# A change to a kernel

A Trainium2 kernel in Tile. Each change is traced through the code before it is run; then its result is given, and at the end why.

## The reference

~~~python
import math
import jax, jax.numpy as jnp
from jax import lax
import numpy as np
D_MODEL = 1024
BATCH = 1
SEQ = 1024
DEPTH = 1
D_SSM = D_MODEL
SSM_GROUP = 16
N_GROUPS = D_SSM // SSM_GROUP
STATE = 64
N_DIR = 2
DT_MIN = 1e-3
DT_MAX = 1e-1
D_CONV = D_MODEL
CONV_W = 3
EPS = 1e-6
SPLIT_SIZES = (D_SSM, D_SSM, D_CONV, D_CONV, D_CONV, D_CONV, D_MODEL, D_MODEL)
D_IN_PROJ = sum(SPLIT_SIZES)
kernel_name = "hybrid_s5_shortconv_gated_block"
def rmsnorm(x, g):
    xf = x.astype(jnp.float32)
    xf = xf * lax.rsqrt(jnp.mean(xf * xf, axis=-1, keepdims=True) + EPS)
    return (xf * g.astype(jnp.float32)).astype(x.dtype)
def cmul(ar, ai, br, bi):
    return ar * br - ai * bi, ar * bi + ai * br
def s5_scan(u, lam_re, lam_im, log_dt, b_re, b_im, c_re, c_im, reverse):
    lam_re = lam_re.astype(jnp.float32)
    lam_im = lam_im.astype(jnp.float32)
    dt = jnp.exp(log_dt.astype(jnp.float32))[:, None]
    mag = jnp.exp(lam_re * dt)
    ab_re, ab_im = mag * jnp.cos(lam_im * dt), mag * jnp.sin(lam_im * dt)
    den = lam_re * lam_re + lam_im * lam_im
    nr, ni = ab_re - 1.0, ab_im
    coef_re = (nr * lam_re + ni * lam_im) / den
    coef_im = (ni * lam_re - nr * lam_im) / den
    bb_re, bb_im = cmul(coef_re[..., None], coef_im[..., None],
                        b_re.astype(jnp.float32), b_im.astype(jnp.float32))
    bu_re = jnp.einsum('blgh,gph->blgp', u, bb_re)
    bu_im = jnp.einsum('blgh,gph->blgp', u, bb_im)
    a_re = jnp.broadcast_to(ab_re, bu_re.shape)
    a_im = jnp.broadcast_to(ab_im, bu_re.shape)
    def combine(e1, e2):
        a1r, a1i, b1r, b1i = e1
        a2r, a2i, b2r, b2i = e2
        ar, ai = cmul(a2r, a2i, a1r, a1i)
        tr, ti = cmul(a2r, a2i, b1r, b1i)
        return ar, ai, tr + b2r, ti + b2i
    _, _, s_re, s_im = lax.associative_scan(combine, (a_re, a_im, bu_re, bu_im),
                                            axis=1, reverse=reverse)
    return (jnp.einsum('blgp,ghp->blgh', s_re, c_re.astype(jnp.float32))
            - jnp.einsum('blgp,ghp->blgh', s_im, c_im.astype(jnp.float32)))
def setup_inputs(seed: int = 0) -> dict:
    key = jax.random.key(seed)
    ks = jax.random.split(key, 20)
    f32 = jnp.float32
    x = jax.random.normal(ks[0], (BATCH, SEQ, D_MODEL), f32)
    norm_g = 1.0 + 0.02 * jax.random.normal(ks[1], (DEPTH, D_MODEL), f32)
    w_in = jax.random.normal(ks[2], (DEPTH, D_MODEL, D_IN_PROJ), f32) * D_MODEL ** -0.5
    n = jnp.arange(STATE, dtype=f32)
    lam_re = -0.5 + 0.01 * jax.random.normal(ks[3], (DEPTH, N_DIR, N_GROUPS, STATE), f32)
    lam_im = math.pi * n + 0.01 * jax.random.normal(ks[4], (DEPTH, N_DIR, N_GROUPS, STATE), f32)
    log_dt = jax.random.uniform(ks[5], (DEPTH, N_DIR, N_GROUPS), f32,
                                minval=math.log(DT_MIN), maxval=math.log(DT_MAX))
    b_scale = (2.0 * SSM_GROUP) ** -0.5
    c_scale = (2.0 * STATE) ** -0.5
    ssm_b_re = jax.random.normal(ks[6], (DEPTH, N_DIR, N_GROUPS, STATE, SSM_GROUP), f32) * b_scale
    ssm_b_im = jax.random.normal(ks[7], (DEPTH, N_DIR, N_GROUPS, STATE, SSM_GROUP), f32) * b_scale
    ssm_c_re = jax.random.normal(ks[8], (DEPTH, N_DIR, N_GROUPS, SSM_GROUP, STATE), f32) * c_scale
    ssm_c_im = jax.random.normal(ks[9], (DEPTH, N_DIR, N_GROUPS, SSM_GROUP, STATE), f32) * c_scale
    ssm_d = jax.random.normal(ks[10], (DEPTH, D_SSM), f32)
    w_glu = jax.random.normal(ks[11], (DEPTH, D_SSM, D_SSM), f32) * D_SSM ** -0.5
    conv_w = jax.random.normal(ks[12], (DEPTH, CONV_W, D_CONV), f32) * CONV_W ** -0.5
    conv_b = 0.01 * jax.random.normal(ks[13], (DEPTH, D_CONV), f32)
    w_branch_a = jax.random.normal(ks[14], (DEPTH, D_SSM, D_MODEL), f32) * D_SSM ** -0.5
    w_branch_b = jax.random.normal(ks[15], (DEPTH, D_CONV, D_MODEL), f32) * D_CONV ** -0.5
    w_out = jax.random.normal(ks[16], (DEPTH, D_MODEL, D_MODEL), f32) * D_MODEL ** -0.5
    final_g = 1.0 + 0.02 * jax.random.normal(ks[17], (D_MODEL,), f32)
    return {"x": x, "norm_g": norm_g, "w_in": w_in, "lam_re": lam_re, "lam_im": lam_im,
            "log_dt": log_dt, "ssm_b_re": ssm_b_re, "ssm_b_im": ssm_b_im,
            "ssm_c_re": ssm_c_re, "ssm_c_im": ssm_c_im, "ssm_d": ssm_d, "w_glu": w_glu,
            "conv_w": conv_w, "conv_b": conv_b, "w_branch_a": w_branch_a,
            "w_branch_b": w_branch_b, "w_out": w_out, "final_g": final_g}
def reference(x, norm_g, w_in, lam_re, lam_im, log_dt, ssm_b_re, ssm_b_im, ssm_c_re,
              ssm_c_im, ssm_d, w_glu, conv_w, conv_b, w_branch_a, w_branch_b, w_out,
              final_g):
    B, L, _ = x.shape
    split_idx = [int(i) for i in np.cumsum(np.array(SPLIT_SIZES))[:-1]]
    h = x
    for layer in range(DEPTH):
        xn = rmsnorm(h, norm_g[layer])
        proj = jnp.einsum('bld,de->ble', xn, w_in[layer])
        u, z_a, v, b_g, c_g, z_b, g_a, g_b = jnp.split(proj, split_idx, axis=-1)
        uf = u.astype(jnp.float32).reshape(B, L, N_GROUPS, SSM_GROUP)
        y = ssm_d[layer].astype(jnp.float32).reshape(N_GROUPS, SSM_GROUP) * uf
        for d in range(N_DIR):
            y = y + s5_scan(uf, lam_re[layer, d], lam_im[layer, d], log_dt[layer, d],
                            ssm_b_re[layer, d], ssm_b_im[layer, d],
                            ssm_c_re[layer, d], ssm_c_im[layer, d], reverse=(d == 1))
        y = jax.nn.gelu(y.reshape(B, L, D_SSM).astype(x.dtype))
        y = y * jax.nn.sigmoid(jnp.einsum('ble,ef->blf', y, w_glu[layer]))
        y_a = y * jax.nn.silu(z_a)
        cv = c_g * v
        pad = (CONV_W - 1) // 2
        cvp = jnp.pad(cv, ((0, 0), (pad, CONV_W - 1 - pad), (0, 0)))
        conv = conv_b[layer]
        for k in range(CONV_W):
            conv = conv + cvp[:, k:k + L] * conv_w[layer, k]
        y_b = b_g * conv * jax.nn.silu(z_b)
        o_a = jnp.einsum('ble,ed->bld', y_a, w_branch_a[layer])
        o_b = jnp.einsum('ble,ed->bld', y_b, w_branch_b[layer])
        merged = jax.nn.sigmoid(g_a) * o_a + jax.nn.sigmoid(g_b) * o_b
        h = h + jnp.einsum('bld,de->ble', merged, w_out[layer])
    return rmsnorm(h, final_g)
_drawn_inputs = setup_inputs
def setup_inputs(seed=0):
    import zlib
    import numpy as np
    out = dict(_drawn_inputs(seed))
    spreads = {}
    factors = {'norm_g': 4.155,
     'lam_re': 64.0,
     'lam_im': 47.576,
     'log_dt': 48.744,
     'ssm_b_re': 64.0,
     'ssm_b_im': 64.0,
     'ssm_c_re': 64.0,
     'ssm_c_im': 64.0,
     'conv_b': 64.0,
     'final_g': 23.699,
     'w_glu': 9.451}
    for name, (base, spread) in spreads.items():
        noise = np.random.default_rng([zlib.crc32(name.encode()), seed]).standard_normal(out[name].shape)
        drawn = base * np.exp(spread * noise) if base else spread * noise
        out[name] = __import__('jax').numpy.asarray(drawn.astype(out[name].dtype))
    for name, factor in factors.items():
        out[name] = (out[name] * factor).astype(out[name].dtype)
    return out
~~~

## The kernel

This version passes the check below. Parts that the changes do not touch are left out, as marked.

~~~python
import math
from contextlib import ExitStack
import concourse.bass as bass
import concourse.tile as tile
from concourse import mybir
from concourse.masks import make_identity
from concourse._compat import with_exitstack
F32 = mybir.dt.float32
F32R = mybir.dt.float32r
I32 = mybir.dt.int32
BF16 = mybir.dt.bfloat16
AF = mybir.ActivationFunctionType
ALU = mybir.AluOpType
PSUM = bass.MemoryType.PSUM
DRAM = bass.MemoryType.DRAM
EPS = 1e-6
NB = 4
MANUAL = {mybir.EngineType.DVE, mybir.EngineType.PE}
LOG2E = 1.4426950408889634
LN2_HI = 0.693359375
LN2_LO = -2.1219444005469057e-4
MAGIC = 12582912.0
def _pieces(x, n, bits=8):
    out = []
    for i in range(n):
        if i == n - 1:
            out.append(x)
            break
        e = math.frexp(x)[1]
        q = 2.0 ** (e - bits)
        p = math.trunc(x / q) * q
        out.append(p)
        x -= p
    return out
PIO2 = _pieces(math.pi / 2, 4) + [0.0]
PIO2[4] = 0.0
def bcast(ap, axis, n):
    shape = list(ap.shape)
    shape.insert(axis, n)
    return ap.unsqueeze(axis).to_broadcast(shape)
@with_exitstack
def block_kernel(
# ... lines 43 to 46 left out
):
    nc = tc.nc
    V, S, G = nc.vector, nc.scalar, nc.gpsimd
    P = 128
    D = 1024
    K = D // P
    T = 8
    NG = 64
    H = 16
    NQ = 4
    GQ = NG // NQ
    L = 8
    NL = P // L
    x_t = x[0].rearrange("(c t) d -> t c d", t=T)
    out_t = out[0].rearrange("(c t) d -> t c d", t=T)
    const = ctx.enter_context(tc.tile_pool(name="const", bufs=1))
    xnp = ctx.enter_context(tc.tile_pool(name="xnp", bufs=1))
    wp = ctx.enter_context(tc.tile_pool(name="wp", bufs=2))
    tp = ctx.enter_context(tc.tile_pool(name="tp", bufs=5))
    dram = ctx.enter_context(tc.tile_pool(name="dram", bufs=1, space=DRAM))
    mmp = ctx.enter_context(tc.tile_pool(name="mmp", bufs=4 - NB // 2, space=PSUM))
    bgp = ctx.enter_context(tc.tile_pool(name="bgp", bufs=NB, space=PSUM))
    def t4(name):
        return tp.tile([P, D], F32, tag="t4", name=name)
    def bank(name):
        return bgp.tile([P, 512], F32, tag="bg", name=name)
    def mm_tile(name):
        return mmp.tile([P, D], F32, tag="mm", name=name)
    def dtile(name, shape):
        return dram.tile(shape, F32, tag=name, name=name)
    ud = [dtile(f"ud{i}", [P, D]) for i in range(K)]
    yd = [dtile(f"yd{i}", [P, D]) for i in range(K)]
    ybd = [dtile(f"ybd{i}", [P, D]) for i in range(K)]
    bd = dtile("bd", [H, NG * 2 * P])
    pw = dtile("pw", [T, NG * 2 * P])
    zsd = [dtile(f"zsd{i}", [P, D]) for i in range(K)]
    zbd = [dtile(f"zbd{i}", [P, D]) for i in range(K)]
    ctd = dtile("ctd", [P, NG // 4 * 192])
    acd = dtile("acd", [P, NQ * L * 4 * GQ])
    gbd = [dtile(f"gbd{i}", [P, D]) for i in range(K)]
    gad = [dtile(f"gad{i}", [P, D]) for i in range(K)]
    ygd = [dtile(f"ygd{i}", [P, D]) for i in range(K)]
    ident = const.tile([P, P], F32, tag="ident", name="ident")
    make_identity(nc, ident)
    mhalf = const.tile([P, 1], F32, tag="mhalf", name="mhalf")
    G.memset(mhalf, -0.5)
    def load_w(w, name):
        raw = wp.tile([P, K, P], F32, tag="wraw", name=f"wr_{name}")
        nc.sync.dma_start(out=raw, in_=w.rearrange("(k p) e -> p k e", p=P))
        hi = wp.tile([P, K, P], F32R, tag="whi", name=f"wh_{name}")
        lo = wp.tile([P, K, P], F32R, tag="wlo", name=f"wl_{name}")
        S.copy(out=hi, in_=raw)
        V.tensor_tensor(out=lo, in0=raw, in1=hi.bitcast(F32), op=ALU.subtract)
        return hi, lo
    def product(w, rhi, rlo, name, by_half=False, w_pair=None, ks=tuple(range(K))):
        whi, wlo = w_pair or load_w(w, name)
        ps = mm_tile(f"ps_{name}")
        matmuls(ps, (whi, wlo), rhi, rlo, ks, by_half, ks[0], ks[-1])
        return ps
    def matmuls(ps, w, rhi, rlo, ks, by_half=False, first=0, last=K - 1):
        pairs = ((w[0], rhi), (w[0], rlo), (w[1], rhi))
        seq = [(k, i, h) for k in ks for i in range(3) for h in range(2)]
        if by_half:
            seq.sort(key=lambda s: s[2])
        for k, i, h in seq:
            l, r = pairs[i]
            nc.tensor.matmul(
                out=ps[:, 512 * h:512 * h + 512],
                lhsT=l[:, k, :],
                rhs=r[k][h] if isinstance(r[k], tuple) else r[k][:, 512 * h:512 * h + 512],
                start=(k == first and i == 0),
                stop=(k == last and i == 2),
            )
    def rstd(ss, pool, name, tagp):
        ms = pool.tile([P, 1], F32, tag=f"{tagp}ms", name=f"ms_{name}")
        V.tensor_scalar(out=ms, in0=ss, scalar1=1.0 / D, scalar2=EPS, op0=ALU.mult, op1=ALU.add)
        r0 = pool.tile([P, 1], F32, tag=f"{tagp}r0", name=f"r0_{name}")
        G.tensor_tensor(out=r0, in0=ms, in1=mhalf, op=ALU.pow)
        q = pool.tile([P, 1], F32, tag=f"{tagp}q", name=f"q_{name}")
        V.tensor_scalar(out=q, in0=r0, scalar1=r0, scalar2=ms, op0=ALU.mult, op1=ALU.mult)
        r1 = pool.tile([P, 1], F32, tag=f"{tagp}r", name=f"r_{name}")
        V.tensor_scalar(out=r1, in0=q, scalar1=-0.5, scalar2=1.5, op0=ALU.mult, op1=ALU.add)
        return r0, r1
    tabs = ctx.enter_context(ExitStack())
    tabp = tabs.enter_context(tc.tile_pool(name="tabp", bufs=1))
    Bt = tabp.tile([P, 2, NG + 1, H], F32, tag="Bt", name="Bt")
    Dk = tabp.tile([P, H], F32, tag="Dk", name="Dk")
    mask = tabp.tile([P, H], F32, tag="mask", name="mask")
    xnh = [xnp.tile([P, D], F32R, tag=f"A0_{k}", name=f"xnh{k}") for k in range(K)]
    xnl = [xnp.tile([P, D], F32R, tag=f"A1_{k}", name=f"xnl{k}") for k in range(K)]
    with ExitStack() as st:
        xp = st.enter_context(tc.tile_pool(name="xp", bufs=3))
        pp = st.enter_context(tc.tile_pool(name="pp", bufs=1))
        rows = pp.tile([40, P], F32, tag="rows", name="rows")
        xts = []
        for t in range(T):
            xt = t4(f"x{t}") if t < 5 else xp.tile([P, D], F32, tag="x", name=f"x{t}")
            xts.append(xt)
        ucol = lambda i: w_in[0][:, P * i:P * i + P]
        nc.sync.dma_start(out=xts[0], in_=x_t[0])
        nc.sync.dma_start(out=xts[1], in_=x_t[1])
# ... lines 148 to 156 left out
        cols = const.tile([P, 40], F32, tag="cols", name="cols")
        cps = bank("cps")
        nc.tensor.transpose(cps[:, 0:40], rows, ident[0:40, 0:40])
        S.copy(out=cols, in_=cps[:, 0:40])
        def normalise(t):
            junk = xp.tile([P, D], BF16, tag="junk", name=f"junk{t}", bufs=2)
            ss = xp.tile([P, 1], F32, tag="ss", name=f"ss{t}")
            S.activation(out=junk, in_=xts[t], func=AF.Square, accum_out=ss)
            r0, r1 = rstd(ss, xp, f"x{t}", "x")
            V.tensor_scalar(out=xts[t], in0=xts[t], scalar1=r0, scalar2=r1, op0=ALU.mult, op1=ALU.mult)
        def turn(ps, t, k):
            o = (t % 4) * P
            nc.tensor.transpose(ps[:, o:o + P], xts[t][:, P * k:P * k + P], ident)
        def keep(ps, h, k):
            hs = slice(512 * h, 512 * h + 512)
            S.activation(out=xnh[k][:, hs], in_=ps, func=AF.Copy, scale=cols[:, k:k + 1])
            V.scalar_tensor_tensor(out=xnl[k][:, hs], in0=ps, scalar=cols[:, k:k + 1],
                                   in1=xnh[k][:, hs].bitcast(F32), op0=ALU.mult, op1=ALU.subtract)
        pst = [bank(f"xt0_{k}") for k in range(NB)]
# ... lines 176 to 182 left out
        for k in range(6):
            keep(pst[k], 0, k)
        for k in (6, 7):
            b_ = bank(f"xt0_{k}")
            for t in range(4):
                turn(b_, t, k)
            keep(b_, 0, k)
        for t in range(4, T):
            normalise(t)
        for kg in range(0, K, NB):
# ... lines 193 to 196 left out
            for k in pst:
                keep(pst[k], 1, k)
        def project_u(i):
            ps = product(ucol(i), xnh, xnl, f"u{i}", by_half=(i < 2), w_pair=w_ahead.get(i))
            us = t4(f"us{i}")
            S.copy(out=us, in_=ps)
            nc.sync.dma_start(out=ud[i], in_=us)
        project_u(0)
        project_u(1)
        def small(name, dt=F32, n=P):
            return pp.tile([NG, n], dt, tag=name, name=name)
# ... lines 208 to 213 left out
        for ri, (b, c) in enumerate(((ssm_b_re, ssm_c_re), (ssm_b_im, ssm_c_im))):
            bt = pp.tile([NG, 2, NG, H], F32, tag=f"braw{ri}", name=f"braw{ri}")
            nc.sync.dma_start(out=bt.rearrange("g d p h -> g d (p h)"), in_=b[0].rearrange("d g p h -> g d (p h)"))
            braw.append(bt)
            ct = pp.tile([P, K, 2, NG], F32, tag=f"craw{ri}", name=f"craw{ri}")
            for d in range(2):
                nc.sync.dma_start(
                    out=ct[:, :, d, :],
                    in_=c[0, d].rearrange("(a g) h p -> (g h) a p", a=K))
            craw.append(ct)
        dpad = pp.tile([H, 4, 32], F32, tag="dpad", name="dpad")
        G.memset(dpad, 0.0)
        nc.sync.dma_start(out=dpad[:, :, 0:H], in_=ssm_d[0].rearrange("(q j h) -> q j h", j=4, h=H))
        def ts2(o, i, s1, s2, op0, op1):
            V.tensor_scalar(out=o, in0=i, scalar1=s1, scalar2=s2, op0=op0, op1=op1)
        def tt(o, a, b, op):
            V.tensor_tensor(out=o, in0=a, in1=b, op=op)
        def stt(o, a, s, b, op0, op1):
            V.scalar_tensor_tensor(out=o, in0=a, scalar=s, in1=b, op0=op0, op1=op1)
        def exp_of(xin, n, tg):
            xc, kk, r, pl = (small(f"{tg}{q}", n=n) for q in ("xc", "kk", "r", "pl"))
            e2 = small(f"{tg}e2", dt=I32, n=n)
            ts2(xc, xin, -200.0, 200.0, ALU.max, ALU.min)
            ts2(kk, xc, LOG2E, MAGIC, ALU.mult, ALU.add)
            ts2(kk, kk, MAGIC, -127.0, ALU.subtract, ALU.max)
            ts2(kk, kk, 128.0, 0.0, ALU.min, ALU.add)
            stt(r, kk, -LN2_HI, xc, ALU.mult, ALU.add)
            stt(r, kk, -LN2_LO, r, ALU.mult, ALU.add)
# ... lines 242 to 247 left out
            tt(pl, pl, e2.bitcast(F32), ALU.mult)
            return pl
        dt = exp_of(ldt, 2, "xd")
        dtb = dt.unsqueeze(2).to_broadcast([NG, 2, NG])
        v3 = lambda a: a.rearrange("g (d p) -> g d p", d=2)
        are, ang = small("are"), small("ang")
        tt(v3(are), v3(lr), dtb, ALU.mult)
# ... lines 255 to 305 left out
        V.reciprocal(out=den, in_=den)
# ... lines 307 to 318 left out
        Q = pp.tile([P, T + 1, 2, NG], F32, tag="Q", name="Q")
        cf = pp.tile([P, 2, NG], F32, tag="cf", name="cf")
        G.memset(Q[:, 0, 0, :], 1.0)
        G.memset(Q[:, 0, 1, :], 0.0)
        S.copy(out=Q[:, 1], in_=aps[:, 0:2 * NG].rearrange("p (r g) -> p r g", r=2))
        S.copy(out=cf, in_=aps[:, 2 * NG:4 * NG].rearrange("p (r g) -> p r g", r=2))
        qt1 = pp.tile([P, 4, NG], F32, tag="qt1", name="qt1")
        qt2 = pp.tile([P, 4, NG], F32, tag="qt2", name="qt2")
# ... lines 327 to 336 left out
        CE = pp.tile([P, NG // 4, 192], F32, tag="CE", name="CE")
        Ein = pp.tile([P, T, 2, NG], F32, tag="Ein", name="Ein")
        S.copy(out=Ein[0:NG], in_=Q[0:NG, T - 1::-1])
        S.copy(out=Ein[NG:P], in_=Q[NG:P, 0:T])
# ... lines 341 to 346 left out
        bt1 = pp.tile([P, 8, NG], F32, tag="bt1", name="bt1")
        bt2 = pp.tile([P, 8, NG], F32, tag="bt2", name="bt2")
# ... lines 349 to 364 left out
        R = pp.tile([P, L, 2, NG], F32, tag="R", name="R")
        S.copy(out=R[:, 0], in_=Q[:, T])
# ... lines 367 to 410 left out
        for ri in range(2):
            for ab in range(2):
# ... lines 413 to 417 left out
                dst = CE[:, 8 * ab:8 * ab + 8, 64 * ri:64 * ri + 64]
                S.activation(out=dst, in_=c_.rearrange("p (b m) -> p b m", b=8), func=AF.Copy,
                             scale=-1.0 if ri else 1.0)
        nc.sync.dma_start(out=ctd, in_=CE.rearrange("p b m -> p (b m)"))
        dps = bank("dps")
        nc.tensor.transpose(dps[:, 0:H], dpad.rearrange("q j h -> q (j h)"), ident[0:H, 0:H])
        S.copy(out=Dk, in_=dps[:, 0:H])
# ... lines 425 to 430 left out
    parts = []
    def vec(us):
        est["dve"] = max(est["dve"], est["pe"]) + us
    def part(ready, us, fn):
        p_ = {"ready": ready, "us": us, "fn": fn, "end": None}
        parts.append(p_)
        return p_
    def put_parts(all_=False):
        while parts and (all_ or parts[0]["ready"] <= est["pe"]):
            p_ = parts.pop(0)
            p_["fn"]()
            est["pe"] += p_["us"]
            p_["end"] = est["pe"]
    def ssm(sp):
        def ready(p_, us):
            return flush[0] or p_["end"] is not None and p_["end"] + us <= est["pe"] + 1.0
        def load_u(blk, name):
            U = sp.tile([P, 4, P], F32, tag="U", name=f"U_{name}", bufs=3)
            base = ud[blk // 2][:, :]
            nc.sync.dma_start(out=U, in_=bass.AP(tensor=base.tensor, offset=base.offset + 4 * (blk % 2) * H * D,
                                                 ap=[[P, P], [H * D, 4], [1, P]]))
            return U
        SBs, lasts = {}, {}
        at = {"n": 0, "t": 20.0}
        def input_block():
            n = at["n"]
            q = n // 4
            if n % 4 == 0:
                SBs[q] = sp.tile([P, P, 2, GQ], F32, tag="SB", name=f"SB{q}", bufs=2)
            SB = SBs[q]
            nm = f"x{n}"
            U = load_u(n, nm)
            rep = []
            for src, outer, tag in ((bd, [[NG * 2 * P, H], [0, T]], "bdt"), (pw, [[0, H], [NG * 2 * P, T]], "pwt")):
                r_ = sp.tile([P, 4, 2, P], F32, tag=tag, name=f"{tag}_{nm}", bufs=2)
                base = src[:, :]
                nc.sync.dma_start(
                    out=r_, in_=bass.AP(tensor=base.tensor, offset=base.offset + 4 * n * 2 * P,
                                        ap=outer + [[1, 4 * 2 * P]]))
                rep.append(r_)
            g_ = sp.tile([P, 4, 2, P], F32, tag="dv", name=f"g_{nm}", bufs=1)
            Wi, pw_ = rep
# ... lines 473 to 476 left out
            V.tensor_tensor(out=Wi[:, :, 1], in0=g_[:, :, 1], in1=pw_[:, :, 1], op=ALU.add)
            vec(3.8)
            gl = 4 * (n % 4)
            def into():
                for ri in range(2):
                    xps = bank(f"xps{ri}_{nm}")
                    x3 = xps.rearrange("p (j c) -> p j c", j=4)
                    for j in range(4):
                        nc.tensor.matmul(out=xps[:, P * j:P * j + P], lhsT=Wi[:, j, ri, :],
                                         rhs=U[:, j, :], start=True, stop=True)
                    dst = SB[:, :, ri, gl:gl + 4].rearrange("p k g -> p g k")
                    S.copy(out=dst[0:NG], in_=x3[0:NG])
                    S.copy(out=dst[NG:P, :, ::-1], in_=x3[NG:P])
# ... lines 490 to 492 left out
        def lags(b):
# ... lines 494 to 496 left out
            V.tensor_tensor(out=ks[:, 7], in0=kf[:, 0:H], in1=ks[:, 7], op=ALU.add)
            vec(0.45)
            toe = sp.tile([P, 4, P], F32, tag="toe", name=f"toe_{b['nm']}")
            for j in range(4):
# ... lines 501 to 505 left out
            def out_():
# ... lines 507 to 512 left out
                ys = sp.tile([P, 4, P], F32, tag="ys", name=f"ys_{b['nm']}")
# ... lines 514 to 519 left out
        def output_block(n, SB):
            gl = 4 * (n % 4)
            nm = f"y{n}"
            U = load_u(n, nm)
            ce = sp.tile([P, 192], F32, tag="ce", name=f"ce_{nm}")
# ... lines 525 to 527 left out
            W = sp.tile([P, 4, 2, T + 2, H], F32, tag="W", name=f"W_{nm}")
# ... lines 529 to 531 left out
            Sx = sp.tile([P, 4, 2, P], F32, tag="Sx", name=f"Sx_{nm}")
# ... lines 533 to 539 left out
            for ri in range(2):
                gt = sp.tile([P, 4, T, H], F32, tag="dv", name=f"gt{ri}_{nm}", bufs=1)
                V.tensor_tensor(out=Wm[:, :, ri], in0=bcast(ct[:, ri], 2, T), in1=er, op=ALU.mult)
                V.tensor_tensor(out=gt, in0=bcast(ct[:, 1 - ri], 2, T), in1=ei, op=ALU.mult)
                V.tensor_tensor(out=Wm[:, :, ri], in0=Wm[:, :, ri], in1=gt,
                                op=ALU.subtract if ri else ALU.add)
            vec(4.1)
            b = dict(nm=nm, n=n, U=U, Sx=Sx, W=W, out=None,
                     Wl=Wm.rearrange("p j r t h -> p j r (t h)"))
            def middle():
# ... lines 550 to 560 left out
                ks = b["ks"] = sp.tile([P, 15, H], F32, tag="ks", name=f"ks_{nm}")
                S.copy(out=ks[:, 0:8].rearrange("p q h -> p (q h)"), in_=kb[:, 0:P])
                S.copy(out=ks[:, 8:15].rearrange("p q h -> p (q h)"), in_=kf[:, H:P])
            b["part"] = part(est["dve"] + 0.5, 1.1, middle)
            return b
        scanned, put_out = set(), set()
        def inputs():
            for n in range(NG // 4):
                while not (flush[0] or at["t"] <= est["pe"] + 1.0) or n >= 8 and n // 4 - 2 not in put_out:
                    yield False
                input_block()
                yield True
        def scans():
            for q in range(NQ):
                while at["n"] < 4 * (q + 1) or not ready(lasts[q], 5.0):
                    yield False
                SB = SBs[q]
                ac = sp.tile([P, L, 2, 2 * GQ], F32, tag="ac", name=f"ac_{q}", bufs=1)
                nc.sync.dma_start(out=ac, in_=acd[:, 4 * L * GQ * q:4 * L * GQ * (q + 1)])
                def step(z, o, i, n, us):
                    t_ = sp.tile([P, NL, 2, 2, GQ], F32, tag="dv", name=f"st_{q}", bufs=1)
                    V.tensor_tensor(out=t_[:, 0:n].rearrange("p b r s g -> p b r (s g)"),
                                    in0=bcast(z.rearrange("p b r g -> p b (r g)"), 2, 2),
                                    in1=bcast(ac[:, i], 1, n), op=ALU.mult)
                    for s_ in range(2):
                        V.tensor_tensor(out=o, in0=o, in1=t_[:, 0:n, :, s_], op=ALU.add)
                    vec(us)
                Z = SB.rearrange("p (b i) r g -> p b i r g", i=L)
                todo = [(Z[:, :, i - 1], Z[:, :, i], 0, NL, 2.72) for i in range(1, L)]
# ... lines 590 to 595 left out
        def outputs():
            bs = []
            for n in range(NG // 4):
                while n // 4 not in scanned:
# ... lines 600 to 603 left out
                    else:
                        yield False
                while len(bs) > 1 and not (bs[-2]["out"] and bs[-2]["out"]["end"] is not None):
                    yield False
                bs.append(output_block(n, SBs[n // 4]))
                if n % 4 == 3:
                    put_out.add(n // 4)
# ... lines 611 to 622 left out
                if got is None:
                    alive.remove(w)
                elif got:
                    yield True
                    break
            else:
                if alive:
                    yield False
    def col(w, i):
        return cols[:, 8 * w + i:8 * w + i + 1]
    def wcol(unit, i):
        return w_in[0][:, D * unit + P * i:D * unit + P * i + P]
    def keep_u(i):
        def done(ps):
            us = t4(f"us{i}")
            S.copy(out=us, in_=ps)
            nc.sync.dma_start(out=ud[i], in_=us)
        return done
    def silu(to, i):
        def done(ps):
            sg = t4(f"sz{i}")
            vec(1.25)
            S.activation(out=sg, in_=ps, func=AF.Sigmoid)
            V.tensor_tensor(out=sg, in0=ps, in1=sg, op=ALU.mult)
            nc.sync.dma_start(out=to[i], in_=sg)
        return done
    def sigm(to, i):
        def done(ps):
            sg = t4(f"sg{i}")
            S.activation(out=sg, in_=ps, func=AF.Sigmoid)
            nc.sync.dma_start(out=to[i], in_=sg)
        return done
    NGA = 4
    items = [(wcol(0, i), keep_u(i)) for i in range(K // 2, K)]
    for i in range(K):
        items += [(wcol(7, i), sigm(gbd, i)), (wcol(1, i), silu(zsd, i))]
    for i in range(K):
        items.append((wcol(5, i), silu(zbd, i)))
        if i < NGA:
            items.append((wcol(6, i), sigm(gad, i)))
    def projections():
        pair, done = load_w(items[0][0], "p0"), None
        for n, (w, next_done) in enumerate(items):
            ps = mm_tile(f"ps_p{n}")
            for k in range(K):
                matmuls(ps, pair, xnh, xnl, [k])
                est["pe"] += 6 * 0.2266
                if k == 0 and done:
                    done(ps_before)
                if k == 1 and n + 1 < len(items):
                    nxt = load_w(items[n + 1][0], f"p{n + 1}")
                    vec(1.18)
                if n + 1 == len(items) and k:
                    if k == 1:
                        late["first"] = load_pair(0)
                    elif 2 <= k <= 6:
                        while "S" not in late:
                            flush[0] = True
                            push()
                        prep(0, late["first"], k)
                yield
            pair, done, ps_before = nxt, next_done, ps
        done(ps_before)
    def slot(pool, tag, k, dt, name):
        return pool.tile([P, D], dt, tag=f"{tag}_{k}", name=f"{name}{k}")
    def split(src, hi, lo):
        S.copy(out=hi, in_=src)
        V.tensor_tensor(out=lo, in0=src, in1=hi.bitcast(F32), op=ALU.subtract)
    ybh, ybl = [], []
    late = {}
    HK = K // 2
    half = (slice(0, 512), slice(512, D))
    def beside():
        with ExitStack() as own:
            sp = own.enter_context(tc.tile_pool(name="sp", bufs=2))
# ... lines 698 to 703 left out
        sx = gs.enter_context(tc.tile_pool(name="sx", bufs=1))
        late["sw"] = gs.enter_context(tc.tile_pool(name="sw", bufs=1))
        late["S"] = {n: [] for n in "1234"}
        for k in range(HK):
            xs = []
            for kk in (k, k + HK):
                x_ = t4(f"xf{kk}")
                V.tensor_tensor(out=x_, in0=xnh[kk].bitcast(F32), in1=xnl[kk].bitcast(F32), op=ALU.add)
                vec(1.18)
                xs.append(x_)
            yield True
            for names, ops in (("31", ((xs[0], 0, xs[0], 1, ALU.subtract), (xs[0], 1, xs[1], 1, ALU.add))),
                               ("24", ((None, 1, xs[0], 0, ALU.subtract), (xs[1], 0, None, 0, ALU.subtract)))):
                f_ = t4(f"s{names}_{k}")
                for h, (l, lh, r, rh, op) in enumerate(ops):
                    V.tensor_tensor(out=f_[:, half[h]], in0=(before if l is None else l)[:, half[lh]],
                                    in1=(f_ if r is None else r)[:, half[rh]], op=op)
                h_ = sx.tile([P, D], F32R, tag=f"h{names}_{k}", name=f"sh{names}_{k}")
                l_ = sx.tile([P, D], F32R, tag=f"l{names}_{k}", name=f"sl{names}_{k}")
                split(f_, h_, l_)
                vec(2.6)
                for h, n in enumerate(names):
                    late["S"][n].append((h_[:, half[h]], l_[:, half[h]]))
                before = f_
                yield True
    pairs7 = [(u, i) for i in range(0, K, 2) for u in (2, 4, 3)] + [(6, i) for i in range(NGA, K, 2)]
    def load_pair(p):
        u, i = pairs7[p]
        w = {}
        for n, q in (("a", i), ("b", i + 1)):
            w[n] = wp.tile([P, K, P], F32, tag="wraw", name=f"wr_{n}{p}")
            nc.sync.dma_start(out=w[n], in_=wcol(u, q).rearrange("(k p) e -> p k e", p=P))
        return w
    def two(p, w, name, src, bufs=1):
        h_ = late["sw"].tile([P, HK, P], F32R, tag=f"h{name}", name=f"h{name}_{p}", bufs=bufs)
        l_ = late["sw"].tile([P, HK, P], F32R, tag=f"l{name}", name=f"l{name}_{p}", bufs=bufs)
        split(src, h_, l_)
        vec(0.66)
        w[name] = (h_, l_)
    def diff(p, w, name, x_, y_):
        f_ = w["fT2"] if name == "T4" else late["sw"].tile([P, HK, P], F32, tag="tf", name=f"f{name}_{p}", bufs=2)
        V.tensor_tensor(out=f_, in0=x_, in1=y_, op=ALU.subtract)
        vec(0.66)
        w["f" + name] = f_
    def prep(p, w, stage):
        a, b = w["a"], w["b"]
        if stage == 2:
            diff(p, w, "T1", b[:, 0:HK], a[:, 0:HK])
            diff(p, w, "T2", b[:, HK:K], w["fT1"])
        elif stage == 3:
            hi = wp.tile([P, K, P], F32R, tag="whi", name=f"ha_{p}")
            lo = wp.tile([P, K, P], F32R, tag="wlo", name=f"la_{p}")
            split(a, hi, lo)
            vec(1.18)
            w["B11"], w["B21"] = (hi[:, 0:HK], lo[:, 0:HK]), (hi[:, HK:K], lo[:, HK:K])
            two(p, w, "T2", w["fT2"])
        elif stage == 4:
            two(p, w, "T1", w["fT1"])
            diff(p, w, "T3", b[:, HK:K], b[:, 0:HK])
        elif stage == 5:
            two(p, w, "T3", w["fT3"])
            diff(p, w, "T4", a[:, HK:K], w["fT2"])
        elif stage == 6:
            two(p, w, "B22", b[:, HK:K])
        elif stage == 0:
            two(p, w, "T4", w["fT4"])
    def seven(p, w):
        sx = late["S"]
        u, i = pairs7[p]
        A = lambda o, h: [(xnh[o + k][:, half[h]], xnl[o + k][:, half[h]]) for k in range(HK)]
        o_ = [held(q, f"v{i + q}") if u == 2 else t4(f"go{p}_{q}") for q in range(2)]
        at = lambda q, h: o_[q][:, half[h]]
        wide = {}
        def prod(n, xs, place=None):
            if place is None:
                ps = bank(f"g{n}_{p}")
            else:
                if place[0] not in wide:
                    wide[place[0]] = mm_tile(f"gw{place[0]}_{p}")
                ps = wide[place[0]][:, half[place[1]]]
            for k in range(HK):
                for i_, (l, r) in enumerate(((0, 0), (0, 1), (1, 0))):
                    nc.tensor.matmul(out=ps, lhsT=w[n][l][:, k, :], rhs=xs[k][r],
                                     start=k == 0 and i_ == 0, stop=k == HK - 1 and i_ == 2)
            est["pe"] += 12 * 0.2266
            return ps
        def plus(q, h, ps, in_, end=False):
            V.tensor_tensor(out=at(q, h), in0=ps, in1=in_, op=ALU.add)
            vec(0.66)
            if end and u >= 6:
                S.activation(out=at(q, h), in_=at(q, h), func=AF.Sigmoid)
        g = prod("B11", A(0, 0))
        yield 0
        S.copy(out=at(0, 0), in_=g)
        g = prod("T2", sx["2"])
        yield 1
        plus(0, 1, g, at(0, 0))
        g = prod("T1", sx["1"], (0, 0))
        yield 2
        plus(1, 0, g, at(0, 1))
        g = prod("T3", sx["3"], (0, 1))
        yield 3
        plus(1, 1, g, at(1, 0), True)
        plus(0, 1, g, at(0, 1))
        g = prod("B21", A(HK, 0))
        yield 4
        plus(0, 0, g, at(0, 0), True)
        g = prod("B22", sx["4"])
        yield 5
        plus(1, 0, g, at(1, 0), True)
        g = prod("T4", A(HK, 1), (1, 0))
        yield 6
        plus(0, 1, g, at(0, 1), True)
        if u >= 6:
            for q in range(2):
                nc.sync.dma_start(out=(gbd if u == 7 else gad)[i + q], in_=o_[q])
        elif u == 2:
            vs[:] = o_
        elif u == 4:
            later_c(i, o_, vs)
        elif u == 3:
            later_b(i, o_)
    jobs, accs, vs = [], {}, []
    def held(q, name):
        return late["sw"].tile([P, D], F32, tag=f"held{q}", name=name)
    def later_c(i, cv, v):
        z = {}
        def by_v(q):
            vec(1.18)
            V.tensor_tensor(out=cv[q], in0=cv[q], in1=v[q], op=ALU.mult)
            z[q] = held(q, f"z{i + q}")
            nc.sync.dma_start(out=z[q], in_=zbd[i + q])
        def begin(q):
            accs[q] = t4(f"acc{i + q}")
            S.activation(out=accs[q], in_=cv[q], func=AF.Identity, scale=col(2, i + q), bias=col(4, i + q))
        def taps(q, w):
            for do, so, n in ((P, 0, 7 * P), (1, 7 * P, P - 1)) if w == 1 else ((0, P, 7 * P), (7 * P, 1, P - 1)):
                V.scalar_tensor_tensor(out=accs[q][:, do:do + n], in0=cv[q][:, so:so + n], scalar=col(w, i + q),
                                       in1=accs[q][:, do:do + n], op0=ALU.mult, op1=ALU.add)
        def gate(q):
            V.tensor_tensor(out=accs[q], in0=accs[q], in1=z[q], op=ALU.mult)
        def first():
            by_v(0)
            begin(0)
        def third():
            gate(0)
            begin(1)
        jobs.extend([first, lambda: by_v(1), lambda: taps(0, 1), lambda: taps(0, 3), third,
                     lambda: taps(1, 1), lambda: taps(1, 3), lambda: gate(1)])
    def later_b(i, yb):
        def end(q):
            V.tensor_tensor(out=yb[q], in0=yb[q], in1=accs[q], op=ALU.mult)
            nc.sync.dma_start(out=ybd[i + q], in_=yb[q])
        jobs.extend([lambda: end(0), lambda: end(1)])
    def yb_ahead(k):
        yt = t4(f"ybt{k}")
        nc.sync.dma_start(out=yt, in_=ybd[k])
        hi = tuple(xnh[2 * k + h][:, half[1]] for h in range(2))
        lo = tuple(xnl[2 * k + h][:, half[1]] for h in range(2))
        for h in range(2):
            split(yt[:, half[h]], hi[h], lo[h])
        ybh.append(hi)
        ybl.append(lo)
    def gates():
        w = late["first"]
        for p in range(len(pairs7)):
            for n in seven(p, w):
                if n == 0:
                    prep(p, w, 0)
                    nxt = load_pair(p + 1) if p + 1 < len(pairs7) else None
                if nxt and n:
                    prep(p + 1, nxt, n)
                for _ in range(min(2, len(jobs))):
                    jobs.pop(0)()
                if p == len(pairs7) - 1 and n in (3, 5):
                    yb_ahead((n - 3) // 2)
                yield
            w = nxt
    with ExitStack() as st:
        st.enter_context(tc.manual_schedule(engines=MANUAL))
        flush = [False]
        side = beside()
        def push():
            while True:
                put_parts(flush[0])
                if not flush[0] and est["dve"] > est["pe"] + 1.0:
                    return
                got = next(side, None)
                if got is None:
                    return put_parts(flush[0])
                if not got and not flush[0]:
                    return
        for _ in projections():
            push()
        flush[0] = True
        push()
        for _ in gates():
            pass
    late["st"].close()
    p2 = ctx.enter_context(tc.tile_pool(name="p2", bufs=1))
    for k in range(2, K):
        yt = t4(f"ybt{k}")
        nc.sync.dma_start(out=yt, in_=ybd[k])
        h_, l_ = slot(p2, "B0", k, F32R, "ybh"), slot(p2, "B1", k, F32R, "ybl")
        split(yt, h_, l_)
        ybh.append(h_)
        ybl.append(l_)
    m1 = []
    for i in range(K):
        ps = product(w_branch_b[0][:, P * i:P * i + P], ybh, ybl, f"ob{i}")
        s_ = slot(p2, "C", i, F32, "m1")
        nc.sync.dma_start(out=s_, in_=gbd[i])
        V.tensor_tensor(out=s_, in0=ps, in1=s_, op=ALU.mult)
        m1.append(s_)
    ygh, ygl = [None] * K, [None] * K
    ks = [4, 5, 6, 7, 0, 1, 2, 3]
    for k in ks:
        yt = t4(f"yt{k}")
        yb_ = yd[k][:, :]
        for t in range(T):
            nc.sync.dma_start(out=yt[:, P * t:P * t + P],
                              in_=bass.AP(tensor=yb_.tensor, offset=yb_.offset + t * H * D,
                                          ap=[[P, 8], [D, H], [1, P]]))
        q = t4(f"yq{k}")
        S.activation(out=q, in_=yt, func=AF.Square)
        V.tensor_scalar(out=q, in0=q, scalar1=0.044715, scalar2=1.0, op0=ALU.mult, op1=ALU.add)
        V.tensor_tensor(out=q, in0=q, in1=yt, op=ALU.mult)
        S.activation(out=q, in_=q, func=AF.Sigmoid, scale=2.0 * math.sqrt(2.0 / math.pi))
        V.tensor_tensor(out=yt, in0=yt, in1=q, op=ALU.mult)
        nc.sync.dma_start(out=ygd[k], in_=yt)
        ygh[k], ygl[k] = slot(xnp, "A0", k, F32R, "ygh"), slot(xnp, "A1", k, F32R, "ygl")
        split(yt, ygh[k], ygl[k])
    yg = []
    for i in range(K):
        ps = product(w_glu[0][:, P * i:P * i + P], ygh, ygl, f"glu{i}", ks=ks)
        zt = t4(f"zt{i}")
        nc.sync.dma_start(out=zt, in_=zsd[i])
        y_ = slot(p2, "B1", i, F32, "yg")
        nc.sync.dma_start(out=y_, in_=ygd[i])
        sg = t4(f"sgl{i}")
        S.activation(out=sg, in_=ps, func=AF.Sigmoid)
        V.tensor_tensor(out=zt, in0=zt, in1=y_, op=ALU.mult)
        V.tensor_tensor(out=y_, in0=zt, in1=sg, op=ALU.mult)
        yg.append(y_)
    yah, yal = [], []
    for k in range(K):
        h_, l_ = slot(xnp, "A0", k, F32R, "yah"), slot(xnp, "A1", k, F32R, "yal")
        split(yg[k], h_, l_)
        yah.append(h_)
        yal.append(l_)
    mh, ml = [], []
    for i in range(K):
        ps = product(w_branch_a[0][:, P * i:P * i + P], yah, yal, f"oa{i}")
        t_ = t4(f"mg{i}")
        nc.sync.dma_start(out=t_, in_=gad[i])
        V.tensor_tensor(out=t_, in0=ps, in1=t_, op=ALU.mult)
        V.tensor_tensor(out=t_, in0=t_, in1=m1[i], op=ALU.add)
        h_, l_ = slot(p2, "C", i, F32R, "mh"), slot(p2, "B0", i, F32R, "ml")
        split(t_, h_, l_)
        mh.append(h_)
        ml.append(l_)
    wo = []
    for h in range(2):
        for k in range(0, K, 2):
            raw = wp.tile([P, 2, 512], F32, tag="wraw", name=f"wor{h}_{k}")
# ... lines 969 to 971 left out
            for j in range(2):
                w_ = slot(p2 if h == 0 else xnp, "B1" if h == 0 else "A0", k + j, F32R, f"wo{h}_")
                split(raw[:, j, :], w_[:, 0:512], w_[:, 512:1024])
                wo.append(w_)
    fg = wp.tile([P, D], F32, tag="whi", name="fg")
    nc.sync.dma_start(out=fg, in_=final_g.partition_broadcast(P))
    res, sss = [], []
    for t in range(T):
        r_ = slot(xnp, "A1", t, F32, "res")
        nc.sync.dma_start(out=r_, in_=x_t[t])
        res.append(r_)
        ss = const.tile([P, 4], F32, tag=f"oss{t}", name=f"oss{t}")
        sss.append(ss)
    for h in range(2):
        for t in range(T):
# ... lines 987 to 989 left out
            for c, (o, n) in enumerate(cuts):
# ... lines 991 to 998 left out
                V.tensor_tensor(out=res[t][:, hs], in0=ps[:, 0:n], in1=res[t][:, hs], op=ALU.add)
                junk = t4(f"oj{h}_{t}_{c}")
                S.activation(out=junk[:, 0:n], in_=res[t][:, hs], func=AF.Square,
                             accum_out=sss[t][:, h + c:h + c + 1])
                V.tensor_tensor(out=res[t][:, hs], in0=res[t][:, hs], in1=fg[:, hs], op=ALU.mult)
            if h == 1:
                st_ = const.tile([P, 1], F32, tag="ost", name=f"ost{t}", bufs=2)
# ... lines 1006 to 1008 left out
                r0, r1 = rstd(st_, const, f"o{t}", "o")
                o_ = t4(f"out{t}")
                if last:
                    V.tensor_tensor(out=r0, in0=r0, in1=r1, op=ALU.mult)
                    S.activation(out=o_[:, 0:384], in_=res[t][:, 0:384], func=AF.Copy, scale=r0)
                    nc.scalar.dma_start(out=out_t[t][:, 0:384], in_=o_[:, 0:384])
                    V.tensor_scalar(out=o_[:, 384:], in0=res[t][:, 384:], scalar1=r0, scalar2=None, op0=ALU.mult)
# ... lines 1016 to 1019 left out
_INS = ['x', 'norm_g', 'w_in', 'lam_re', 'lam_im', 'log_dt', 'ssm_b_re', 'ssm_b_im', 'ssm_c_re',
        'ssm_c_im', 'ssm_d', 'w_glu', 'conv_w', 'conv_b', 'w_branch_a', 'w_branch_b', 'w_out', 'final_g']
_OUTS = [((1, 1024, 1024), 'float32')]
def kernel(**inputs):
# ... lines 1024 to 1030 left out
    for name in _INS:
        a = _np.ascontiguousarray(inputs[name])
        arrays[f"in_{name}_dram"] = a
        args.append(nc.dram_tensor(f"in_{name}_dram", a.shape, _mybir.dt.from_np(a.dtype), kind="ExternalInput").ap())
    for i, (shape, dtype) in enumerate(_OUTS):
        dt = _mybir.dt.from_np(_np.dtype(dtype))
        args.append(nc.dram_tensor(f"out_{i}_dram", shape, dt, kind="ExternalOutput").ap())
    with _tile.TileContext(nc) as tc:
        block_kernel(tc, *args)
    r = _run(nc, [arrays], core_ids=[0])
    got = tuple(r.results[0][f"out_{i}_dram"] for i in range(len(_OUTS)))
    return got[0]
~~~

## The check

Each version is built for the chip and then run in the instruction-level simulator with its race detector on. The run must end, and the outputs must be finite and agree with the reference within bounds. A version can fail by a data race, a semaphore race, a deadlock, NaN or inf, wrong values, a read of memory that it has not written, or a refusal by the build. The simulator fills memory that was never written with NaN and refuses most reads of bytes that still belong to an earlier tile. Tile gives a tile its slot at its first write; tiles of one tag take their slots in the order in which the code first writes them, while other ready work may be reordered; a deadlock over slots is found when the kernel is built.

## Change 1, to the kernel above

~~~diff
--- before.py
+++ after.py
@@ -81,6 +81,7 @@
     pw = dtile("pw", [T, NG * 2 * P])
     zsd = [dtile(f"zsd{i}", [P, D]) for i in range(K)]
     zbd = [dtile(f"zbd{i}", [P, D]) for i in range(K)]
+    vd = [dtile(f"vd{i}", [P, D]) for i in range(2)]
     ctd = dtile("ctd", [P, NG // 4 * 192])
     acd = dtile("acd", [P, NQ * L * 4 * GQ])
     gbd = [dtile(f"gbd{i}", [P, D]) for i in range(K)]
@@ -632,34 +633,35 @@
         return cols[:, 8 * w + i:8 * w + i + 1]
     def wcol(unit, i):
         return w_in[0][:, D * unit + P * i:D * unit + P * i + P]
-    def keep_u(i):
+    def keep(to):
         def done(ps):
-            us = t4(f"us{i}")
+            us = t4("us")
             S.copy(out=us, in_=ps)
-            nc.sync.dma_start(out=ud[i], in_=us)
+            nc.sync.dma_start(out=to, in_=us)
         return done
-    def silu(to, i):
+    def silu(to):
         def done(ps):
-            sg = t4(f"sz{i}")
+            sg = t4("sz")
             vec(1.25)
             S.activation(out=sg, in_=ps, func=AF.Sigmoid)
             V.tensor_tensor(out=sg, in0=ps, in1=sg, op=ALU.mult)
-            nc.sync.dma_start(out=to[i], in_=sg)
+            nc.sync.dma_start(out=to, in_=sg)
         return done
-    def sigm(to, i):
+    def sigm(to):
         def done(ps):
-            sg = t4(f"sg{i}")
+            sg = t4("sg")
             S.activation(out=sg, in_=ps, func=AF.Sigmoid)
-            nc.sync.dma_start(out=to[i], in_=sg)
+            nc.sync.dma_start(out=to, in_=sg)
         return done
-    NGA = 4
-    items = [(wcol(0, i), keep_u(i)) for i in range(K // 2, K)]
+    NGA = 6
+    items = [(wcol(0, i), keep(ud[i])) for i in range(K // 2, K)]
     for i in range(K):
-        items += [(wcol(7, i), sigm(gbd, i)), (wcol(1, i), silu(zsd, i))]
+        items += [(wcol(7, i), sigm(gbd[i])), (wcol(1, i), keep(zsd[i]))]
     for i in range(K):
-        items.append((wcol(5, i), silu(zbd, i)))
+        items.append((wcol(5, i), silu(zbd[i])))
         if i < NGA:
-            items.append((wcol(6, i), sigm(gad, i)))
+            items.append((wcol(6, i), sigm(gad[i])))
+    items += [(wcol(2, i), keep(vd[i])) for i in range(2)]
     def projections():
         pair, done = load_w(items[0][0], "p0"), None
         for n, (w, next_done) in enumerate(items):
@@ -726,7 +728,7 @@
                     late["S"][n].append((h_[:, half[h]], l_[:, half[h]]))
                 before = f_
                 yield True
-    pairs7 = [(u, i) for i in range(0, K, 2) for u in (2, 4, 3)] + [(6, i) for i in range(NGA, K, 2)]
+    pairs7 = [(u, i) for i in range(0, K, 2) for u in (2, 4, 3)][1:] + [(6, i) for i in range(NGA, K, 2)]
     def load_pair(p):
         u, i = pairs7[p]
         w = {}
@@ -826,35 +828,40 @@
     jobs, accs, vs = [], {}, []
     def held(q, name):
         return late["sw"].tile([P, D], F32, tag=f"held{q}", name=name)
+    def z(q, h):
+        return xnl[2 * q + h][:, half[1]].bitcast(F32)
     def later_c(i, cv, v):
-        z = {}
         def by_v(q):
             vec(1.18)
             V.tensor_tensor(out=cv[q], in0=cv[q], in1=v[q], op=ALU.mult)
-            z[q] = held(q, f"z{i + q}")
-            nc.sync.dma_start(out=z[q], in_=zbd[i + q])
         def begin(q):
             accs[q] = t4(f"acc{i + q}")
             S.activation(out=accs[q], in_=cv[q], func=AF.Identity, scale=col(2, i + q), bias=col(4, i + q))
         def taps(q, w):
+            vec(1.4)
             for do, so, n in ((P, 0, 7 * P), (1, 7 * P, P - 1)) if w == 1 else ((0, P, 7 * P), (7 * P, 1, P - 1)):
                 V.scalar_tensor_tensor(out=accs[q][:, do:do + n], in0=cv[q][:, so:so + n], scalar=col(w, i + q),
                                        in1=accs[q][:, do:do + n], op0=ALU.mult, op1=ALU.add)
-        def gate(q):
-            V.tensor_tensor(out=accs[q], in0=accs[q], in1=z[q], op=ALU.mult)
         def first():
             by_v(0)
             begin(0)
-        def third():
-            gate(0)
+        def fourth():
+            taps(0, 3)
             begin(1)
-        jobs.extend([first, lambda: by_v(1), lambda: taps(0, 1), lambda: taps(0, 3), third,
-                     lambda: taps(1, 1), lambda: taps(1, 3), lambda: gate(1)])
+        jobs.extend([first, lambda: by_v(1), lambda: taps(0, 1), fourth, lambda: taps(1, 1), lambda: taps(1, 3)])
+        for q in range(2):
+            for h in range(2):
+                nc.sync.dma_start(out=z(q, h), in_=zbd[i + q][:, half[h]])
     def later_b(i, yb):
+        def gate(q):
+            vec(1.18)
+            V.tensor_tensor(out=yb[q], in0=yb[q], in1=accs[q], op=ALU.mult)
         def end(q):
-            V.tensor_tensor(out=yb[q], in0=yb[q], in1=accs[q], op=ALU.mult)
+            vec(1.3)
+            for h in range(2):
+                V.tensor_tensor(out=yb[q][:, half[h]], in0=yb[q][:, half[h]], in1=z(q, h), op=ALU.mult)
             nc.sync.dma_start(out=ybd[i + q], in_=yb[q])
-        jobs.extend([lambda: end(0), lambda: end(1)])
+        jobs.extend([lambda: gate(0), lambda: end(0), lambda: gate(1), lambda: end(1)])
     def yb_ahead(k):
         yt = t4(f"ybt{k}")
         nc.sync.dma_start(out=yt, in_=ybd[k])
@@ -866,6 +873,9 @@
         ybl.append(lo)
     def gates():
         w = late["first"]
+        for q in range(2):
+            vs.append(held(q, f"v{q}"))
+            nc.sync.dma_start(out=vs[q], in_=vd[q])
         for p in range(len(pairs7)):
             for n in seven(p, w):
                 if n == 0:
@@ -873,7 +883,7 @@
                     nxt = load_pair(p + 1) if p + 1 < len(pairs7) else None
                 if nxt and n:
                     prep(p + 1, nxt, n)
-                for _ in range(min(2, len(jobs))):
+                if jobs:
                     jobs.pop(0)()
                 if p == len(pairs7) - 1 and n in (3, 5):
                     yb_ahead((n - 3) // 2)
@@ -938,10 +948,13 @@
         ps = product(w_glu[0][:, P * i:P * i + P], ygh, ygl, f"glu{i}", ks=ks)
         zt = t4(f"zt{i}")
         nc.sync.dma_start(out=zt, in_=zsd[i])
+        sz = t4(f"sz{i}")
+        S.activation(out=sz, in_=zt, func=AF.Sigmoid)
         y_ = slot(p2, "B1", i, F32, "yg")
         nc.sync.dma_start(out=y_, in_=ygd[i])
         sg = t4(f"sgl{i}")
         S.activation(out=sg, in_=ps, func=AF.Sigmoid)
+        V.tensor_tensor(out=zt, in0=zt, in1=sz, op=ALU.mult)
         V.tensor_tensor(out=zt, in0=zt, in1=y_, op=ALU.mult)
         V.tensor_tensor(out=y_, in0=zt, in1=sg, op=ALU.mult)
         yg.append(y_)
~~~

### Trace

1. The hunks in order.
- `vd`: two new DRAM tiles `[128,1024]`, one tag each.
- `keep_u`, `silu`, `sigm` become `keep(to)`, `silu(to)`, `sigm(to)`, with constant t4 names. `zsd` now receives raw z_a. `NGA` goes 4 to 6, and two unit 2 items go to `vd`.
- `pairs7` loses `(2,0)` and has one unit 6 pair.
- A new `z(q,h)` is the upper half of `xnl[2q+h]`, replacing the `held` z tiles. Jobs are regrouped, and the multiplication by z moves to `later_b`.
- `gates` loads `vs` from `vd` into `held0/1`, and one job runs per yield instead of two.
- The GLU loop adds t4 `sz`, a Sigmoid and a DVE multiply.

2. Names. `keep` already exists as `keep(ps, h, k)`. Its printed calls run in the set-up block before `def keep(to)` is reached, and `project_u` does not call it. The new `z` takes its own arguments; `scans` has `step(z, ...)` as a local parameter. The repeated name "us" has a match in `name=f"st_{q}"`, which `step` issues several times per q. Slots follow the tag, which remains "t4".

3. Item coverage. The count is 4 + 16 + 8 + 6 + 2 = 36. Unit 6 goes to `gad[0..5]` here; `range(6, 8, 2)` gives pair (6,6), which writes `gad[6]` and `gad[7]`. `pairs7` is (4,0),(3,0),(2,2),(4,2),(3,2),(2,4),...,(3,6),(6,6), 12 entries. Unit 2 columns 0 and 1 are v, the third of `SPLIT_SIZES`. Item 34 is evacuated at k=0 of item 35, and item 35 by the final `done(ps_before)`, so both DMAs into `vd` precede `gates()` in the code. Tile orders the read of `vd[q]` behind them as a dependency on the DRAM tile. On the last item `load_pair(0)` now fetches (4,0), whose `prep` does not depend on the unit.

4. Is `late["sw"]` present when `gates` calls `held`? Yes: it is set just before `late["S"]`, and the last item loops until "S" is in `late`. `held0` and `held1` carry only v now. The first v is read by `by_v(0)` and `by_v(1)` in p=1, n=0 and n=1. The next writer is (2,2) at p=2, after those reads. `vs[:] = o_` mutates the list that `later_c` captured, but the mutation comes at the end of p=2, when both reads have been issued.

5. Does z overwrite live activations? z occupies `xnl[0..3]`, columns 512 to 1023. `seven` reads `A(0,0)`: k 0..3, first half; `A(HK,0)`: k 4..7, first half; `A(HK,1)`: k 4..7, second half. None of these is the z region. The projections and the sums in `beside` read it, but they are issued before `gates`, and the first z DMA comes at the end of p=0. Their results live in `sx`. Region closed for the products.

6. Types and engines for z. The tile is F32R, and the access is bitcast to F32, so the DMA from F32 `zbd` does not cast. The Trainium skill's DMA page says a float32r destination always casts and needs the GpSimd queue; here the destination access is float32, so the sync queue is legal. The DVE reads SBUF operands from partition 0. Could a builder check object to unrounded F32 in a tile that matmuls read as F32R? The halves that `seven` reads keep their rounded writers, and the z halves are rewritten through F32R `split` before the ob products read them. No printed line shows a whole-tile check; this stays a residual doubt.

7. z over time. Trip i=0: DMAs at the end of p=0 fill all four halves. `later_b` queues `gate0,end0,gate1,end1` at the end of p=1; these run in p=2 at n=0,1,2,3. The next z DMA is at the end of p=3, so Tile puts it behind those reads. Middle trip i=2: the same, with p=3, p=4 and p=5. Last trip i=6: (4,6) is p=9, (3,6) is p=10, and the four jobs run in p=11 at n=0..3. `yb_ahead(0)` follows the job at n=3 and writes `xnl[0]`, `xnl[1]`, whose z was last read by `end(0)` at n=1. `yb_ahead(1)` at n=5 writes `xnl[2]`, `xnl[3]`, last read by `end(1)` at n=3. All are later in code than the reads, on the DVE for `lo`.

8. Do jobs overflow with one per yield? Each pair has seven yields. Six jobs from `later_c` run at n=0..5 of (3,i), and four from `later_b` at n=0..3 of the next pair. None remains at the end, and `accs[q]` is rebound only in the next (3,i+2), after its gate.

9. The t4 slots, five of them, are the deadlock question. First writes around (4,i),(3,i): cv0, cv1; acc0 in job n=0; yb0 after yield 0; yb1 by `plus(1,0)` after yield 2. That makes five live. acc1 in `fourth` at n=3 is sixth and needs cv0's slot. Does cv0's last read wait on acc1? No: `fourth` calls `taps(0, 3)`, cv0's last reader, before `begin(1)`. That DVE read needs only cv0 and acc0. So acc1 enters on ACT, and `taps(1,1)` follows on the DVE. cv0' at (4,i+2) takes cv1's slot, free since `taps(1,3)`, and cv1' takes acc0's, free since gate(0). acc0', yb0' and yb1' take those of yb0, yb1 and acc1, all freed before.

10. Last pair: go0 is written after gate(0) has freed acc0, and go1 after gate(1) has freed acc1. `yb_ahead(0)` takes a slot with yb0's DMA already issued. `ybt1` needs at most an output whose DMA has been issued. No cycle.

11. Do the new DVE positions stall PE in a loop? PE waits for earlier `plus` reads of banks; a delayed job waits for ACT, DMA or older DVE results. z and the first v come by DMAs issued before their uses. `prep` still precedes the jobs and uses unchanged tags.

12. GLU loop. Order of first writes is zt, sz, sg per i. Five slots hold zt0, sz0, sg0, zt1, sz1; sg1 needs a slot released, and sz0's is released by the first multiply of i=0, which needs zt0 and sz0, both earlier. No wait goes forward. The values are z · sigmoid(z) · y · sg, the reference's silu(z_a) form. The added ACT and DVE operands are SBUF F32.

13. Arithmetic for y_b. `accs` now holds conv alone, since `begin` and both taps run without the gate. `gate` gives b·conv, `end` multiplies each half by its silu(z_b), and the DMA into `ybd` follows both halves. Channel index `i + q` agrees across `zbd`, `accs` and `ybd`.

14. Space: the changed SBUF tags are unchanged in size, so no total moves; `vd` is in DRAM. The omitted lines of `beside` and the output functions are not touched by the diff.

15. Weighing. No certain fault was found. The riskiest new access is the z DMA into `xnl[2q+h]`'s upper half, closed by `A(0, 0)`, `A(HK, 0)`, `A(HK, 1)`, which never read that region, and by the pop of `end(1)` ahead of `yb_ahead`. Next is acc1's sixth t4 slot, closed by `taps(0, 3)` before `begin(1)`. A build check on F32R writers remains a small risk. The forecast is a pass.

Verdict before the run: it passes the check (chance of passing: 83 in 100).

### Result

The version passed the check.

## Why change 1 passed

A near version produced NaN or inf:

~~~text
NonfiniteError: ybd6_97 has 131072 nan elements, 100%
~~~

From that version to this one (the hunks that bear on the fault; 3 others are left out):

~~~diff
--- before.py
+++ after.py
@@ -633,32 +634,33 @@
     def wcol(unit, i):
         return w_in[0][:, D * unit + P * i:D * unit + P * i + P]
-    def keep_u(i):
+    def keep(to):
         def done(ps):
-            us = t4(f"us{i}")
+            us = t4("us")
             S.copy(out=us, in_=ps)
-            nc.sync.dma_start(out=ud[i], in_=us)
+            nc.sync.dma_start(out=to, in_=us)
         return done
-    def silu(to, i):
+    def silu(to):
         def done(ps):
-            sg = t4(f"sz{i}")
+            sg = t4("sz")
             vec(1.25)
             S.activation(out=sg, in_=ps, func=AF.Sigmoid)
             V.tensor_tensor(out=sg, in0=ps, in1=sg, op=ALU.mult)
-            nc.sync.dma_start(out=to[i], in_=sg)
+            nc.sync.dma_start(out=to, in_=sg)
         return done
-    def sigm(to, i):
+    def sigm(to):
         def done(ps):
-            sg = t4(f"sg{i}")
+            sg = t4("sg")
             S.activation(out=sg, in_=ps, func=AF.Sigmoid)
-            nc.sync.dma_start(out=to[i], in_=sg)
+            nc.sync.dma_start(out=to, in_=sg)
         return done
-    NGA = 8
-    items = [(wcol(0, i), keep_u(i)) for i in range(K // 2, K)]
+    NGA = 6
+    items = [(wcol(0, i), keep(ud[i])) for i in range(K // 2, K)]
     for i in range(K):
-        items += [(wcol(7, i), sigm(gbd, i)), (wcol(1, i), silu(zsd, i))]
+        items += [(wcol(7, i), sigm(gbd[i])), (wcol(1, i), keep(zsd[i]))]
     for i in range(K):
-        items.append((wcol(5, i), silu(zbd, i)))
+        items.append((wcol(5, i), silu(zbd[i])))
         if i < NGA:
-            items.append((wcol(6, i), sigm(gad, i)))
+            items.append((wcol(6, i), sigm(gad[i])))
+    items += [(wcol(2, i), keep(vd[i])) for i in range(2)]
     def projections():
         pair, done = load_w(items[0][0], "p0"), None
@@ -727,5 +729,5 @@
                 before = f_
                 yield True
-    pairs7 = [(u, i) for i in range(0, K, 2) for u in (2, 4, 3)] + [(6, i) for i in range(NGA, K, 2)]
+    pairs7 = [(u, i) for i in range(0, K, 2) for u in (2, 4, 3)][1:] + [(6, i) for i in range(NGA, K, 2)]
     def load_pair(p):
         u, i = pairs7[p]
~~~

The tightest place is the end of `gates()`. It pops jobs only inside the pair loop, one per yield (`if jobs:`), and nothing drains `jobs` afterwards. `later_b` appends its four jobs only after the last yield of a unit 3 pair, so another pair must follow (3,6).

The near version had `NGA = 8`. Then `range(NGA, K, 2)` in `pairs7` is empty and (3,6) is the last pair. Its `gate` and `end` jobs never ran, so `nc.sync.dma_start(out=ybd[i + q], in_=yb[q])` was never issued for i=6, and `ybd[6]` kept the NaN fill. The message says so: `ybd6_97` has 131072 NaN elements, which is 128 × 1024, the whole tile. `ybd[7]` would be unwritten for the same reason, though the message does not name it.

Here `NGA = 6` puts (6,6) after (3,6). Its seven yields hold the four jobs, at n=0 to 3, and both `ybd` stores are issued before the loop ends. The `[1:]` removes only the first pair and leaves the tail alone.

The rule comes from the code, and the check's NaN fill exposes it. The earlier kernel, with `NGA = 4`, was protected by (6,4) and (6,6) at the tail. The pass shows nothing about the chip, where this was not run.

The trace in hindsight. The forecast was right. Steps 7 and 8 decided it: p=10 is (3,6), p=11 is (6,6), four jobs run at n=0 to 3, and "None remains at the end". Recounted, that holds: 11 pairs remain after `[1:]`, plus one, with seven yields each. The 36 items and the five live t4 tiles also recount. Step 15 ranked the z DMA as the riskiest access and did not single out the drain that the near version lacked. Step 6's doubt about a builder check on F32R tiles is settled for this build by the pass. Step 14's remark on `beside` and the output functions holds, since the printed diff changes neither. The trace named no second fault.

To carry over. When deferred jobs are popped only inside a loop and a change alters its last entries or its pops per trip, count the jobs queued by the final producer against the yields after it, and confirm that each buffer read later has its store issued.
